# A change to a kernel

A Trainium2 kernel in raw Bass. Each change is traced through the code before it is run; then its result is given, and at the end why.

## The inputs

From the reference program:

~~~python
D_MODEL = 2048
BATCH = 1
SEQ = 256
DEPTH = 1
HEAD_DIM = 64
MIX_WIDTH = D_MODEL
SWA_WIDTH = 3 * MIX_WIDTH // 8
SWA_HEADS = SWA_WIDTH // HEAD_DIM
SWA_KV_HEADS = SWA_HEADS // 3
SWA_GROUP = SWA_HEADS // SWA_KV_HEADS
WINDOW = 128
SWA_BLOCK = 128
REL_BUCKETS = 32
REL_MAX_DIST = 128
GLA_WIDTH = 3 * MIX_WIDTH // 8
GLA_HEADS = 4
GLA_DV = GLA_WIDTH // GLA_HEADS
GLA_DK = GLA_DV // 2
GLA_LOWRANK = 16
GLA_CHUNK = 64
GATE_NORMALIZER = 16.0
GATE_LOG_MIN = -1.0
SB_WIDTH = MIX_WIDTH - SWA_WIDTH - GLA_WIDTH
SB_HEADS = SB_WIDTH // HEAD_DIM
SB_BLOCK = 128
D_FF = 4 * D_MODEL
RMS_EPS = 1e-6
NEG_INF = -1e30
PROJ_SIZES = (
    SWA_WIDTH, SWA_KV_HEADS * HEAD_DIM, SWA_KV_HEADS * HEAD_DIM,
    GLA_HEADS * GLA_DK, GLA_HEADS * GLA_DK, GLA_WIDTH, GLA_WIDTH, GLA_LOWRANK,
    SB_WIDTH, SB_WIDTH, SB_WIDTH,
)
PROJ_WIDTH = sum(PROJ_SIZES)
CTX_LEN = 256
GRID_W = 64
N_MIXERS = 3
MIXER_NA = 0
MIXER_GMLP = 1
MIXER_CONV = 2
NA_HEADS = 16
WIN_H = 8
WIN_W = 16
def setup_inputs(seed=0):
    out = dict(first_inputs(seed))
    for name, value in second_inputs(seed + 1).items():
        if name != "x":
            out[name + "_2"] = value
    return out
def setup_inputs(seed=0):
    import zlib
    import numpy as np
    out = dict(_drawn_inputs(seed))
    spreads = {}
    factors = {'swa_sinks': 4.052,
     'gla_gate_b': 4.154,
     'gla_norm': 3.685,
     'sb_out_norm': 2.789,
     'norm_mix_g_2': 8.0,
     'b_ada_2': 3.089,
     'na_q_g_2': 8.0,
     'na_k_g_2': 8.0,
     'na_rpb_2': 8.0,
     'ffn_conv_b_2': 27.274,
     'norm_ffn_g_2': 5.202}
    for name, (base, spread) in spreads.items():
        noise = np.random.default_rng([zlib.crc32(name.encode()), seed]).standard_normal(out[name].shape)
        drawn = base * np.exp(spread * noise) if base else spread * noise
        out[name] = __import__('jax').numpy.asarray(drawn.astype(out[name].dtype))
    for name, factor in factors.items():
        out[name] = (out[name] * factor).astype(out[name].dtype)
    return out
~~~

## The kernel

This version passes the check below. Parts that the changes do not touch are left out, as marked.

~~~python
import math
from contextlib import ExitStack, contextmanager
import numpy as np
import concourse.bass as bass
from concourse import mybir
F32 = mybir.dt.float32
F32R = mybir.dt.float32r
ACT = mybir.ActivationFunctionType
ALU = mybir.AluOpType
AXX = mybir.AxisListType.X
P = 128
S = 256
RT = S // P
D = 2048
KC = D // P
HD = 64
SWA_W = 768
DK, DV, LR, CH = 96, 192, 16, 64
SB_W = 512
NH, NHD = 16, 128
GRID, WIN_W = 64, 16
FFN = 5504
# ... lines 23 to 29 left out
PANELS_IN = [
# ... lines 31 to 35 left out
RING = 4
# ... lines 37 to 51 left out
NCONST = _at
def shape_constants():
# ... lines 54 to 65 left out
    first = np.clip(qc - WIN_W // 2, 0, GRID - WIN_W)
# ... lines 67 to 78 left out
C_ADAB, C_GATEB, C_CONV = 114, 210, 214
NCOLS = C_CONV + 4 * 2 * FC
# ... lines 81 to 85 left out
OT_AT = 5 * KC
FIRST_TERMS = {7: range(16, 19), 8: range(19, 23), 9: range(23, 27), 10: range(27, 30), 11: range(30, 32)}
class Steps:
    def __init__(self, eng, sem):
        self.eng, self.sem, self.n, self.turns = eng, sem, 0, []
    def mark(self, ins):
        ins.then_inc(self.sem, 1)
        self.n += 1
    def wait(self, back=0):
        value = self.n - back
        for var, per in self.turns:
            value = var * per + value
        self.eng.wait_ge(self.sem, value)
    def done(self, ins):
        self.mark(ins)
        self.wait()
# ... lines 102 to 112 left out
def program(nc, t, out):
    ctx = ExitStack()
    with ctx:
        def sb(name, shape, dt=F32):
            return ctx.enter_context(nc.sbuf_tensor(name, shape, dt))
        def sem(name):
            return ctx.enter_context(nc.semaphore(name))
# ... lines 120 to 131 left out
        cols = sb("cols", [P, NCOLS])
        mods = sb("mods", [P, 96])
# ... lines 134 to 144 left out
        with nc.sbuf_tensor("cst", [P, NCONST], F32) as cst, nc.sbuf_tensor("arena", [P, 17152], F32) as arena:
# ... lines 146 to 152 left out
        ps = ctx.enter_context(nc.psum_tensor("ps", [P, 8, 512], F32))
        G = [ps[:, 0:2, :], ps[:, 2:4, :]]
        Gf = [g.rearrange("p a b -> p (a b)") for g in G]
        X = [ps[:, 4 + b, :] for b in range(4)]
        Z = [ps[:, 4 * q:4 * q + 4, :] for q in range(2)]
        ADA_AT = [ps[:, 2 + 4 * b:4 + 4 * b, :].rearrange("p a b -> p (a b)")[:, 0:ADA_W] for b in range(2)]
        GD = [ps[:, 4 * q:4 * q + 2, :] for q in range(2)]
        X01 = ps[:, 4:6, :].rearrange("p a b -> p (a b)")
        def C(name):
            return cst[:, CONST[name][0]:CONST[name][1]]
        def area(first, *shape):
            n = int(np.prod(shape))
            v = arena[:, first:first + n]
            if len(shape) == 1:
                return v
            names = "abcd"[:len(shape)]
            return v.rearrange(f"p ({' '.join(names)}) -> p {' '.join(names)}",
                               **{names[i]: shape[i] for i in range(len(shape) - 1)})
        ident, ones = C("ident"), C("ones")
# ... lines 172 to 188 left out
        xs = area(0, RT, D)
# ... lines 190 to 196 left out
        nfin = area(11008, D)
        ctxr = area(13056, RT, D)
# ... lines 199 to 206 left out
        pT = area(8448, 2, 512)
        nsq = area(9472, 1024)
        nrs = area(10496, 1024)
# ... lines 210 to 217 stand in the diff
        cvt = area(6144, 1024)
        zz = [area(7168 + 1024 * q, 1024) for q in range(2)]
        negsink, sink = stat[:, 0:12], stat[:, 12:24]
        smax, snm, sden, ses = (stat[:, 24 + 24 * i:48 + 24 * i] for i in range(4))
        ssum, rstd = stat[:, 120:132], stat[:, 132:144]
        mss, mrs = stat[:, 144:156], stat[:, 156:168]
# ... lines 224 to 229 stand in the diff
        unit_used = sem("unit_used")
        drained = [sem("drained0"), sem("drained1")]
        act_step, dve_step, pool_step = sem("act_step"), sem("dve_step"), sem("pool_step")
# ... lines 233 to 239 left out
        ss_a, rstd_ok, turned, a_hi, a_lo = (sem(n) for n in ("ss_a", "rstd_ok", "turned", "a_hi", "a_lo"))
# ... lines 241 to 262 left out
        cond_ok, coef_ok = sem("cond_ok"), sem("coef_ok")
        eh_ok = sem("eh_ok")
        n_eh, n_s, n_t, n_nm, n_p, n_pn, n_tr, n_pt, n_o, n_oc = (sem("na_" + n) for n in
# ... lines 266 to 272 stand in the diff
        D0_IN, D1_IN = 10, 6
        D_OUT = (D0_IN + 2, D1_IN + 2)
        D_MLP = (D_OUT[0] + 16, D_OUT[1] + 16)
        D_NA = (D_MLP[0], D_MLP[1] + 8)
        D_WO = (D_NA[0] + 2, D_NA[1] + 2)
        D_F1 = (D_WO[0] + 12, D_WO[1] + 12)
# ... lines 279 to 299 left out
        def _(sp):
            def load(u0, j, dst, src):
                if not (isinstance(u0, int) and u0 + j < RING):
                    sp.wait_ge(lo_done, u0 + (j - RING + 1))
                sp.dma_start(dst, src).then_inc(raw_full[j % RING], 16)
            def wide(u0, j, w, src, kk=2):
                dst = raw[:, j % RING, :].rearrange("p (k n) -> p k n", n=512)[:, 0:kk, 0:w]
                load(u0, j, dst, src)
            x_rows = t["x"].rearrange("b (r p) d -> p (b r) d", p=P)
            sp.dma_start(ident, t["consts"][:, 0:P]).then_inc(ident_in, 16)
# ... lines 310 to 313 left out
            for n, (name, c0, w) in enumerate(PANELS_IN):
                for j in range(8):
                    u = 8 * n + j
                    if name == "BV0":
                        if u >= RING:
                            sp.wait_ge(lo_done, u - RING + 1)
                        dst = raw[:, j % RING, :].rearrange("p (k n) -> p k n", n=512)
                        sp.dma_start(dst[:, :, 0:LR], w_in[:, 2 * j:2 * j + 2, 3584:3600]).then_inc(lr_ok[j % RING], 16)
                        sp.dma_start(dst[:, :, LR:400], w_in[:, 2 * j:2 * j + 2, 2048:2432])\
# ... lines 323 to 327 left out
                    if u == 3:
                        sp.dma_start(cst[:, P:], t["consts"][:, P:]).then_inc(cst_in, 16)
# ... lines 330 to 360 left out
            with sp.Fori(1, 9) as i:
                for j in range(12):
                    first = (D, 0, 2 * D)[j // 4]
# ... lines 364 to 384 left out
            for j in range(16):
                c0 = 5120 + (j // 8) * FFN
# ... lines 387 to 396 left out
            for r in range(RT):
                sp.wait_ge(x_done, 4 + r)
                sp.dma_start(out_rows[:, r, 1536:D], x[:, r, 1536:D]).then_inc(stored, 16)
            sp.wait_ge(stored, 80)
        @block.gpsimd
        def _(pool):
# ... lines 403 to 406 left out
            pool.dma_start(sink, bass.AP(t["swa_sinks"].tensor, 0, [[0, P], [1, 12]])).then_inc(small_in, 16)
            pool.dma_start(gw[0:LR, :], t["gla_gate_w"][0]).then_inc(small_in, 16)
            own.wait()
# ... lines 410 to 433 left out
            pool.dma_start(bias_dram, bass.AP(bias_row.tensor, 0, [[0, P], [1, 12 * S]])).then_inc(ft_out, 16)
# ... lines 435 to 454 left out
            def ada_load(s, e, wait=True):
                if wait:
# ... lines 457 to 463 left out
            pool.dma_start(nfin, bass.AP(t["norm_final"].tensor, 0, [[0, P], [1, D]])).then_inc(nf_in, 16)
# ... lines 465 to 468 left out
            def turn(e, off):
                n = (3, 4, 5).index(e)
                pool.wait_ge(a_lo, TURN_AT[e] + 2)
                for at in range(1, 8):
                    pool.wait_ge(a_hi, TURN_AT[e] + 2 * at + 2)
                    pool.wait_ge(a_f, KC * n + 2 * at + 2)
                    k = slice(2 * at, 2 * at + 2)
                    pool.tensor_tensor(alo[:, k, off:off + S], turned_f[:, at % 2],
                                       ahi[:, k, off:off + S].bitcast(F32), ALU.subtract).then_inc(a_lo, 2)
            def turn_lo(e, at):
# ... lines 479 to 481 left out
                if e == 3:
                    for c in range(2):
                        pool.tensor_tensor(ctx_rows(1, 2 * at + c, 0, S), turned_c[:, at % 2, c],
                                           ctx_rows(0, 2 * at + c, 0, S).bitcast(F32), ALU.subtract).then_inc(a_lo, 1)
                else:
                    ks = slice(2 * at, 2 * at + 2)
                    pool.tensor_tensor(alo[:, ks, S:2 * S], turned_f[:, at % 2], ahi[:, ks, S:2 * S].bitcast(F32), ALU.subtract)\
                        .then_inc(a_lo, 2)
# ... lines 490 to 517 left out
            for c in range(14):
                pool.wait_ge(a_hi, OT_AT + c + 1)
                pool.tensor_tensor(alo[:, c, S:2 * S], oT[:, c, :], ahi[:, c, S:2 * S].bitcast(F32), ALU.subtract)\
                    .then_inc(a_lo, 1)
# ... lines 522 to 524 left out
        def _(act):
# ... lines 526 to 535 left out
            def split(u0, j, w=1024, extra=None):
# ... lines 537 to 545 left out
                act.activation(a, b, ACT.Copy).then_inc(hi_done, 1)
# ... lines 547 to 575 left out
            def evac_in(n):
# ... lines 577 to 585 left out
                elif name in ("BR0", "BR1", "BV0", "BV1"):
# ... lines 587 to 589 left out
                    c0 = 384 * int(name[2])
# ... lines 591 to 600 left out
            def swa(part, s):
# ... lines 602 to 611 left out
                elif part == "swa_b":
# ... lines 613 to 616 left out
                    act.activation(swp[:, s % 2, 0:k], X[2][:, 0:k], ACT.Copy).then_inc(w_pt, 1)
            def gla_a(n):
                if n == 0:
# ... lines 620 to 623 left out
                    own.wait()
# ... lines 625 to 635 left out
                if n == 1:
                    act.wait_ge(gla["turn"], 2)
                    for r in range(RT):
                        act.activation(kend[:, r, :], X[2 + r][:, 0:4 * DK], ACT.Copy).then_inc(gla["kend"], 1)
                if n in (2, 3):
# ... lines 641 to 643 left out
                    act.activation(m, ps[:, 4:6, 0:384], ACT.Copy).then_inc(gla["ic"], 1)
# ... lines 645 to 678 left out
            for m in range(8 * len(PANELS_IN)):
# ... lines 680 to 682 left out
                if n < len(PANELS_IN):
                    name, _, w = PANELS_IN[n]
# ... lines 685 to 725 left out
            def mlp_up(g):
                with own.loop(0, 2, 4) as i:
                    for j in range(4, 20):
# ... lines 729 to 734 left out
                        if j % 8 == 3:
# ... lines 736 to 739 left out
                            act.activation(ahi[:, bass.ds(i * 8 + 4 * q, 4), S:2 * S],
                                           sqr.rearrange("p (c t) -> p c t", t=S), ACT.Copy).then_inc(hid_a, 1)
# ... lines 742 to 756 left out
            act.activation(ctxr[:, 0, :], ctxr[:, 0, :], ACT.Copy, scale=rstd[:, 10:11]).then_inc(ctx_ok, 1)
            mlp_up(3)
            junk_a = X[2]
            def final_squares(n):
                cs = slice(512 * n, 512 * n + 512)
                act.wait_ge(drained[n % 2], D_MLP[n % 2] - 1 + n // 2)
# ... lines 763 to 767 left out
            def turn_step(e, at):
# ... lines 769 to 771 left out
                for c in range(2):
# ... lines 773 to 777 left out
                    else:
                        act.activation(own_rows(0, k, 0, S), z, ACT.Identity, scale=coefs[:, k:k + 1],
                                       bias=mods[:, k:k + 1]).then_inc(a_hi, 1)
# ... lines 781 to 786 left out
            cs3 = slice(1536, D)
# ... lines 788 to 793 left out
            def scale_piece(c, dst, src, by):
                cs = slice(512 * c, 512 * c + 512)
                act.activation(dst[:, 0, cs], src[:, 0, cs], ACT.Copy, scale=by).then_inc(xs_a, 1)
# ... lines 797 to 808 left out
            own.done(act.activation(frms[:, 2, :], fsum[:, 0:2], ACT.Ln, scale=1.0 / D, bias=EPS))
# ... lines 810 to 812 left out
            act.activation(ones_r[:, :], ones, ACT.Copy)
# ... lines 814 to 819 left out
            def attend_a(i, m, lag=0):
                if not lag:
                    attend_exp(i, m)
                if 1 <= m - lag <= 4:
                    T = m - 1 - lag
                    a = i * 4 + (T - 4)
                    act.wait_ge(n_tr, a + (1 + AHEAD))
                    act.wait_ge(n_o, a + (AHEAD - 1))
# ... lines 828 to 833 stand in the diff
                act.wait_ge(n_norm, i * 3 + ((1 if r == 2 else 0) + AHEAD))
                act.activation(v, X[2], ACT.Ln, scale=1.0 / NHD, bias=EPS).then_inc(n_rs, 1)
                act.wait_ge(n_rs, i * 6 + (2 * r + 1 + AHEAD))
                act.activation(v, v, ACT.Exp, scale=-0.5).then_inc(n_rs, 1)
            def na_turn(i, first):
                u0 = i * 12 + U_NA
                for m in range(12):
                    if not (first and m == 0):
                        split(u0, m + 3)
                    if m == 0 and not first:
                        act.wait_ge(unit_used, u0)
                        act.activation(vv, Gf[1].rearrange("p (c t) -> p c t", t=S), ACT.Copy).then_inc(drained[1], 1)
                    if not first:
                        attend_a(i, m)
                    if m == 4:
                        act.wait_ge(unit_used, u0 + 4)
                        act.activation(nsq, Gf[0], ACT.Square)
                        act.activation(nsq_hi[:, :], Gf[0], ACT.Square).then_inc(n_sqa, 1)
# ... lines 852 to 859 stand in the diff
                    if m == 8:
                        act.wait_ge(unit_used, u0 + 8)
                        act.activation(nsq[:, 0:512], X[0], ACT.Square)
# ... lines 863 to 868 stand in the diff
            def heads_hi(chunks):
                for c in chunks:
                    act.wait_ge(n_oc, AHEAD + (NH - 2 if c < NH - 2 else NH))
                    act.activation(ahi[:, c, S:2 * S], oT[:, c, :], ACT.Copy).then_inc(a_hi, 1)
            act.wait_ge(unit_used, U_WO)
            heads_hi(range(4))
            act.activation(vv, Gf[1].rearrange("p (c t) -> p c t", t=S), ACT.Copy).then_inc(drained[1], 1)
# ... lines 876 to 881 left out
                    heads_hi((2 * m + 4, 2 * m + 5))
            heads_hi((14, 15))
# ... lines 884 to 889 stand in the diff
                    for r in range(RT):
                        own.done(act.activation(junk_w, x[:, r, 512 * n:512 * n + 512], ACT.Square,
                                                accum_out=psq[:, r, n:n + 1]))
# ... lines 893 to 900 stand in the diff
            act.sem_inc(psq2_ok, 1)
            act.wait_ge(mean_ok, 1)
            own.done(act.activation(frms[:, 1, :], frms[:, 0, :], ACT.Ln, scale=1.0 / D, bias=EPS))
# ... lines 904 to 906 left out
            g_ffn, b_ffn = (lambda k: coefs[:, 32 + k:33 + k]), (lambda k: mods[:, 48 + k:49 + k])
# ... lines 908 to 920 left out
            def conv_copy(pair, q, nc_, used):
                act.wait_ge(unit_used, used)
                act.activation(zz[q][:, 0:S * nc_].rearrange("p (c t) -> p c t", t=S), Z[q][:, 0:nc_, S:2 * S], ACT.Copy)                    .then_inc(z_half, 1)
            def conv_a(pair, q, nc_, summed):
                act.wait_ge(drained[q], summed)
                dst = (held, cvt)[q]
                act.wait_ge(f_h, pair * 3 + AHEAD)
                for c in range(nc_):
                    at = C_CONV + q * FC + c
                    ins = act.activation(dst[:, S * c:S * c + S], zz[q][:, S * c:S * c + S], ACT.Identity,
                                         scale=cols[:, bass.ds(pair * 4 + (at + 4 * FC), 1)],
                                         bias=cols[:, bass.ds(pair * 4 + at, 1)])
# ... lines 933 to 937 left out
            def hidden_hi(pair, n_local, nc_, down):
                act.wait_ge(unit_used, down)
                act.wait_ge(f_h, pair * 3 + (AHEAD + 1))
                act.activation(ahi[:, bass.ds(n_local * 4, nc_), S:2 * S],
                               cvt[:, 0:S * nc_].rearrange("p (c t) -> p c t", t=S), ACT.Copy).then_inc(f_h, 1)
# ... lines 943 to 964 left out
        def _(dve):
# ... lines 966 to 977 left out
            def turn(e, off, gain, shift=None, order=range(8), at_=range(8)):
                for at in at_:
                    dve.wait_ge(a_hi, TURN_AT[e] + 2 * at + 2)
                    if shift and (at >= 2 or e == 4):
                        dve.wait_ge(a_lo, TURN_AT[e] + 2 * at - 2)
                    for c in range(2):
# ... lines 984 to 989 left out
                        else:
                            dve.scalar_tensor_tensor(out=alo[:, k, off:off + S], in0=z, scalar=gain(k), in1=hi,
                                                     op0=ALU.mult, op1=ALU.subtract).then_inc(a_lo, 1)
# ... lines 993 to 1003 left out
            dve.tensor_copy(cols[:, 0:16], Gf[1][:, 0:16]).then_inc(cols_ok, 1)
# ... lines 1005 to 1020 left out
            def evac_in(n):
                name = PANELS_IN[n][0]
                done, gf = drained[n % 2], Gf[n % 2]
# ... lines 1024 to 1035 left out
                nc_, dst = {"Q0": (3, sq_[:, 0:3, :]), "Q1": (3, sq_[:, 3:6, :]), "CQ": (4, cq), "CK": (4, ck)}[name]
                dve.tensor_tensor(dst, gf[:, 0:S * nc_].rearrange("p (c t) -> p c t", t=S),
                                  rb.unsqueeze(1).to_broadcast([P, nc_, S]), ALU.mult).then_inc(done, 1)
# ... lines 1039 to 1070 left out
            def gla_v(n):
                gd = gla
                if n in (0, 12):
# ... lines 1074 to 1080 left out
                    own.wait()
# ... lines 1082 to 1108 left out
                if n in (4, 5, 6):
                    c = n - 4
                    dve.wait_ge(gd["ds"], c + 1)
                    for h in range(4):
                        src = ps[0:DK, 6 + h // 2, DV * (h % 2):DV * (h % 2) + DV]
                        dst = state[0:DK, DV * h:DV * h + DV]
# ... lines 1115 to 1121 left out
                if n in (5, 6, 7):
# ... lines 1123 to 1127 left out
                    dve.tensor_tensor(m, m, ps[p0:p0 + CH, 4:6, 0:384], ALU.add).then_inc(gd["add"], 1)
# ... lines 1129 to 1145 left out
            def finish_v(part, n):
                a, b = ((0, SWA_W), (1536, D), (768, 1536))[n if part[:4] == "norm" else 2]
                if part == "norm_a":
# ... lines 1149 to 1166 left out
                    own.wait()
# ... lines 1168 to 1173 left out
                if part == "gate":
# ... lines 1175 to 1185 left out
                    own.wait()
# ... lines 1187 to 1192 left out
            for m in range(8 * len(PANELS_IN)):
                n, j = divmod(m + 3, 8)
                if m == 6:
                    dve.wait_ge(colT, 2)
                    dve.tensor_copy(cols[:, 16:C_CONV], Gf[1][:, 16:C_CONV]).then_inc(cols_ok, 1)
                    dve.tensor_copy(fT[0:12, :], Gf[1][0:12, S:2 * S]).then_inc(ft_ok, 1)
                    dve.tensor_copy(cols[:, C_CONV:NCOLS], Gf[1][:, 512:512 + NCOLS - C_CONV]).then_inc(cols_ok, 1)
# ... lines 1200 to 1229 left out
            def add_panel(n, q, used, done):
                dve.wait_ge(unit_used, used)
                v = x[:, :, 512 * n:512 * n + 512] if isinstance(n, int) else x[:, :, bass.ds(n * 512, 512)]
                dve.tensor_tensor(v, v, G[q], ALU.add).then_inc(done, 1)
# ... lines 1234 to 1265 left out
            def ada_slot(s, ks, cx):
                for k in ks:
# ... lines 1268 to 1271 left out
                    if k:
                        own.wait(1 if cx else 0)
                    own.mark(ada_term(s, k, piece, accL, 0, k == 0))
                    if cx:
                        if k:
                            own.wait(1)
                        own.mark(ada_term(s, k, piece, accC, 16, k == 0))
                    if k % 2 == 1:
                        own.wait()
# ... lines 1281 to 1315 left out
            def chunk_sums(dst, turned_, count, src, n, done):
                dve.wait_ge(turned_, count)
                dve.tensor_reduce(dst, src[:, 0:P * n].rearrange("p (c r) -> p c r", r=P), AXX, ALU.add).then_inc(done, 1)
            def final_product(n):
                cs = slice(512 * n, 512 * n + 512)
                if n == 2:
                    dve.wait_ge(a_lo, TURN_AT[4])
                dve.wait_ge(drained[n % 2], D_MLP[n % 2] - 1 + n // 2)
                dve.tensor_tensor(xs[:, :, cs], x[:, :, cs], nfin[:, cs].unsqueeze(1).to_broadcast([P, RT, 512]), ALU.mult)\
                    .then_inc(y_ok, 1)
            def turn_step(e, at):
                s = 8 * (e - 3) + at
                dve.wait_ge(a_hi, TURN_AT[3] + 2 * s + 2)
                if at >= 2:
                    dve.wait_ge(a_lo, TURN_AT[3] + 2 * s - 2)
# ... lines 1331 to 1344 left out
            own.mark(dve.tensor_tensor(mods[:, 0:32], mods[:, 0:32], cols[:, C_ADAB:C_ADAB + 32], ALU.add))
            own.done(dve.tensor_tensor(modc[:, 0:32], modc[:, 0:32], cols[:, C_ADAB:C_ADAB + 32], ALU.add))
            for v, o in ((mods, 0), (modc, 16)):
                dve.scalar_tensor_tensor(out=coefs[:, o:o + 16], in0=v[:, 16:32], scalar=1.0, in1=cols[:, 32:48],
# ... lines 1349 to 1356 left out
            cs3 = slice(1536, D)
# ... lines 1358 to 1363 left out
            own.done(dve.tensor_tensor_reduce(ps[:, 3, :], xs[:, 1, cs3], xs[:, 1, cs3], 1.0, 0.0, ALU.mult, ALU.add, fsq[:, 3, 3:4]))
            dve.wait_ge(fsq_ok, 1)
            own.done(dve.tensor_reduce(fsum[:, :], fsq[:, :, :], AXX, ALU.add))
            own.done(dve.tensor_scalar(frms[:, 0, :], fsum[:, 0:2], EPS / D, EPS * EPS, ALU.mult, ALU.add))
            dve.scalar_tensor_tensor(out=frms[:, 0, :], in0=fsum[:, 2:4], scalar=1.0 / D, in1=frms[:, 0, :],
                                     op0=ALU.mult, op1=ALU.add).then_inc(fvar_ok, 1)
            def scale_piece(c, dst, src, by):
                cs = slice(512 * c, 512 * c + 512)
                dve.tensor_scalar(dst[:, 1, cs], src[:, 1, cs], by, None, ALU.mult).then_inc(xs_v, 1)
# ... lines 1373 to 1390 left out
            def spread_early(m):
                if m in (1, 2):
# ... lines 1393 to 1405 stand in the diff
                    a = i * 4 + (m - 4)
                    hh, qb = m // 2, m % 2
# ... lines 1408 to 1413 left out
                    own.mark(dve.scalar_tensor_tensor(out=v[:, 0:S], in0=X[1][:, 0:S], scalar=NA_SCALE,
# ... lines 1415 to 1422 left out
                if m - lag in (3, 5):
                    hh = (m - lag - 3) // 2
                    dve.wait_ge(n_o, i * 4 + (m - lag - 5 + AHEAD))
                    dve.tensor_copy(oT[:, bass.ds(i * 2 + (hh - 2), 1), :], X[3][:, 0:S].unsqueeze(1)).then_inc(n_oc, 1)
            def norm(i, r):
                dve.wait_ge(n_rs, i * 6 + (2 * r + 2 + AHEAD))
                if r < 2:
                    dve.scalar_tensor_tensor(out=kT[:, r, :], in0=Gf[0][:, 512 * r:512 * r + 512], scalar=KG,
# ... lines 1431 to 1450 left out
            def ada_out(i, s):
                chunk_sums(mods[:, bass.ds(i * 6 + (45 + 3 * s), 3)], ada_mm, i * 2 + (ADA_N + s), (X[1], X[3])[s], 3, ada_col)
            def na_turn(i, first):
                u0 = i * 12 + U_NA
                for m in range(12):
                    if not (first and m == 0):
# ... lines 1457 to 1461 left out
                    if first:
# ... lines 1463 to 1471 left out
                    if m == 10:
                        norm(i, 2)
                        if not first:
# ... lines 1475 to 1485 left out
            dve.wait_ge(a_lo, OT_AT + 14)
            dve.wait_ge(a_hi, OT_AT + 16)
            dve.tensor_tensor(alo[:, 14:16, S:2 * S], oT[:, 14:16, :], f(ahi[:, 14:16, S:2 * S]), ALU.subtract)\
                .then_inc(a_lo, 2)
            def ffn_gate(j):
                if 11 <= j < 19:
                    ada_terms(8, range(2 * j - 22, 2 * j - 20))
                if j == 21:
                    ada_out(8, 0)
                    dve.wait_ge(ada_col, ADA_N + 16)
# ... lines 1496 to 1506 stand in the diff
                gg = gate[:, bass.ds(n * 512, 512)].unsqueeze(1).to_broadcast([P, RT, 512])
                v = x[:, :, bass.ds(n * 512, 512)]
# ... lines 1509 to 1512 left out
            def add_last(q, used, done):
                dve.wait_ge(unit_used, used)
                tt = tmp.rearrange("p (r n) -> p r n", r=RT)
                cs = slice(1536, D)
                own.mark(dve.tensor_tensor(tt[:, 0, :], G[q][:, 0, :], gb[:, cs], ALU.mult))
                dve.tensor_tensor(tt[:, 1, :], G[q][:, 1, :], gb[:, cs], ALU.mult).then_inc(done, 1)
                own.wait()
# ... lines 1520 to 1525 stand in the diff
                    n = j // 8 - 1
# ... lines 1527 to 1537 stand in the diff
            dve.wait_ge(coef_ok, 3)
# ... lines 1539 to 1546 stand in the diff
            turn(5, 0, g_ffn, b_ffn, at_=(1,))
            scale_piece(2, xs, x, frms[:, 1, 1:2])
            turn(5, 0, g_ffn, b_ffn, at_=(2,))
            scale_piece(3, xs, x, frms[:, 1, 1:2])
            turn(5, 0, g_ffn, b_ffn, at_=(3,))
            split(U_FFN, 3)
            for j in (4, 5):
# ... lines 1554 to 1559 stand in the diff
                for r in range(RT):
                    dve.wait_ge(*((half_rows, 1) if r == 0 else (unit_used, U_DOWN + 24)))
                    own.done(dve.tensor_tensor(tt[:, r, :], GD[1][:, r, :], gb2[:, cs], ALU.mult))
# ... lines 1563 to 1567 left out
            def conv_v(pair, q, nc_, summed):
                dst = (held, cvt)[q]
                dve.wait_ge(drained[q], summed)
                dve.wait_ge(f_a, pair * 3 + (1 + 2 * q))
                for tap in (0, 2):
                    for c in range(nc_):
                        z = zz[q][:, S * c:S * c + S]
                        v = dst[:, S * c:S * c + S]
                        w = cols[:, bass.ds(pair * 4 + (C_CONV + 2 * FC * (1 + tap) + q * FC + c), 1)]
# ... lines 1577 to 1586 left out
            def hidden_lo(pair, n_local, nc_):
                dve.wait_ge(f_h, pair * 3 + (AHEAD + 2))
                dst = (slice(None), bass.ds(n_local * 4, nc_), slice(S, 2 * S))
                rows_ = cvt[:, 0:S * nc_].rearrange("p (c t) -> p c t", t=S)
                dve.tensor_tensor(alo[dst], rows_, f(ahi[dst]), ALU.subtract).then_inc(f_h, 1)
# ... lines 1592 to 1601 left out
            with own.loop(0, 2, 12) as g:
                with own.loop(0, 4, 2) as n:
                    conv_pair(g * 4 + n, n, g * 96 + n * 16 + U_FFN, 4, [g * 6 + n + D_WO[q] for q in range(2)])
                with own.loop(0, 2, 2) as n:
                    for j in range(6, 22):
                        split(g * 96 + n * 16 + (U_FFN + 64), j)
                        if j % 8 == 3:
                            q = j // 8 - 1
                            add_gated(n * 2 + q, q, g * 96 + n * 16 + (U_FFN + 64 + 8 * q + 8), drained[q],
                                      g * 6 + n + (D_WO[q] + 4 + 1), gb2, GD)
# ... lines 1612 to 1614 left out
            for j in range(6, 24):
                split(U_DOWN, j)
                if j % 6 == 3:
                    n = j // 6 - 1
                    add_gated(n, n % 2, U_DOWN + 6 * n + 6, drained[n % 2], D_F1[n % 2] + 3 + n // 2 + 1, gb2, GD)
# ... lines 1620 to 1622 left out
        def _(pe):
# ... lines 1624 to 1678 left out
            def turn_rows(e, src, ready, order=range(8), at_=range(8)):
                for w in ready:
                    pe.wait_ge(*w)
                for at in at_:
                    if at >= 4 or e == 4:
                        pe.wait_ge(a_lo, TURN_AT[e] + 2 * (at - 4) + 2)
# ... lines 1685 to 1693 left out
            pe.transpose(Gf[1][:, 0:16], colrow[0:16, 0, :], ident[0:16, 0:16]).then_inc(colT, 1)
# ... lines 1695 to 1697 left out
            def other_columns():
# ... lines 1699 to 1709 left out
                pe.matmul(Gf[1][0:12, S:2 * S], relb[0:32, :], C("bucket")[0:32, :], start=True, stop=True).then_inc(colT, 1)
            def swa(part, s):
                n, c = divmod(s, 6)
                w = P if n == 0 else S
                if part == "swa_a":
                    if s == 0:
                        pe.wait_ge(drained[0], 6)
                        pe.wait_ge(drained[1], 1)
                        pe.wait_ge(a_lo, KC)
# ... lines 1719 to 1845 left out
            for m in range(8 * len(PANELS_IN)):
                n, j = divmod(m, 8)
                name, _, w = PANELS_IN[n]
# ... lines 1849 to 1854 left out
                if n == 0:
                    if j < 7:
                        first_steps(((0, 1, 2), (3, 4), (5,), (6,), (7,), (), ())[j])
                    pe.wait_ge(a_lo, 2 * j + 2)
# ... lines 1859 to 1886 left out
                if m == 13:
                    pe.wait_ge(dg_ok, 1)
                    pe.wait_ge(a_lo, KC)
                    pe.matmul(X[0][:, 0:S], ones, dg, start=True, stop=True).then_inc(rb_mm, 1)
# ... lines 1891 to 1895 left out
            for n in range(4):
                q = n % 2
                pe.wait_ge(drained[q], (D0_IN, D1_IN)[q] + n // 2)
                for j in range(8):
                    if n == 0 and j == RING:
                        finish_p("turn", 2)
                    if n == 0:
                        pe.wait_ge(a_lo, TURN_AT[1] + 2 * j + 2)
# ... lines 1904 to 1913 left out
            def ctx_step(at):
# ... lines 1915 to 1917 left out
                if at >= 2:
                    pe.wait_ge(a_lo, TURN_AT[3] + 2 * at - 2)
# ... lines 1920 to 1925 left out
            def mlp_turn(g, cx, first=False, last=False):
                for i in range(2):
                    for q in range(2):
# ... lines 1929 to 1933 left out
                        for j in range(8):
                            if i == 1 and q == 1 and j == 6:
                                ada_turn(accL, ADA_AT[0], [(ada_done, g * 16 + 8)], n=6)
                            if first and i == 0 and q == 0:
                                pe.wait_ge(a_lo, TURN_AT[2] + 2 * j + 2)
# ... lines 1939 to 1963 left out
            def own_steps(steps):
                for at in steps:
                    if at == 0:
                        pe.wait_ge(ada_col, ADA_N)
                    if at < 4:
                        pe.wait_ge(a_lo, TURN_AT[4])
                    else:
                        pe.wait_ge(a_lo, TURN_AT[4] + 2 * at - 6)
# ... lines 1972 to 1988 left out
            def first_keys():
                w = lambda m: (v[:, m % RING, :].rearrange("p (k n) -> p k n", n=256) for v in (whi, wlo))
                pe.wait_ge(drained[0], D_MLP[0])
                pe.wait_ge(a_lo, TURN_AT[4])
# ... lines 1993 to 1997 left out
                for m in range(4):
                    pe.wait_ge(a_lo, TURN_AT[4] + 4 * m + 4)
# ... lines 2000 to 2002 left out
            def attend_p(i, m, lag=0):
# ... lines 2004 to 2012 left out
                if 1 <= m - lag <= 4:
# ... lines 2014 to 2019 left out
                    for k in range(4):
                        ins = pe.transpose(X[2][:, P * k:P * k + P], pr[:, T % 2, P * k:P * k + P], ident)
                    ins.then_inc(n_tr, 1)
                if 2 <= m - lag <= 5:
# ... lines 2024 to 2027 left out
                    if T == 0:
                        pe.wait_ge(drained[1], i + D_MLP[1])
# ... lines 2030 to 2045 left out
            def na_turn(i, first):
                u0 = i * 12 + U_NA
                if first:
                    first_keys()
                for m in range(4 if first else 0, 12):
# ... lines 2051 to 2053 left out
                    if m == 0:
                        pe.wait_ge(n_norm, i * 3 + (AHEAD - 1))
                    if m == 4:
# ... lines 2057 to 2064 stand in the diff
                        st, sp_ = k == 0, k == KC - 1
                        if part == 0 and sp_:
                            for c in range(2):
                                cs = slice(P * c, P * c + P)
                                for rows_, at in ((own_rows, 0), (ctx_rows, S)):
                                    for y, (a, b) in enumerate(terms(wh[:, kk, cs], wl[:, kk, cs], rows_(0, k, 0, S),
                                                                     rows_(1, k, 0, S), True)):
                                        ins = pe.matmul(G[0][:, c, at:at + S], a, b, start=False, stop=y == 2,
                                                        skip_group_check=True)
                        elif part == 0:
                            for c in range(2):
                                cs = slice(P * c, P * c + P)
                                for y, (a, b) in enumerate(terms(wh[:, kk, cs], wl[:, kk, cs], both[:, 0, 512 * k + S:512 * k + 3 * S],
                                                                 both[:, 1, 512 * k + S:512 * k + 3 * S], True)):
                                    ins = pe.matmul(G[0][:, c, :], a, b, start=st and y == 0, stop=False, skip_group_check=True)
                        elif part == 1:
                            for c in range(2):
                                cs = slice(P * c, P * c + P)
                                for y, (a, b) in enumerate(terms(wh[:, kk, cs], wl[:, kk, cs], own_rows(0, k, 0, S), own_rows(1, k, 0, S), True)):
                                    ins = pe.matmul(X[0][:, S * c:S * c + S], a, b, start=st and y == 0 and c == 0,
                                                    stop=sp_ and y == 2, skip_group_check=True)
                        else:
                            for r in range(4):
                                rows_ = ctx_rows if r >= 2 else own_rows
                                for y, (a, b) in enumerate(terms(wh[:, kk, :], wl[:, kk, :], rows_(0, k, P * (r % 2), P),
                                                                 rows_(1, k, P * (r % 2), P), False)):
# ... lines 2091 to 2103 stand in the diff
                        second_slot(i)
                    if m in (6, 7):
                        norm_sums(i, m - 6)
                    if m == 9 and not first:
# ... lines 2108 to 2115 left out
            for n in range(4):
                q = n % 2
                pe.wait_ge(drained[q], n // 2 + D_NA[q])
                for j in range(8):
                    if n == 0:
                        pe.wait_ge(a_lo, OT_AT + 2 * j + 2)
                    unit_rows(U_WO, 8 * n + j, q, 2 * j, S)
                    if n == 0 and j < 6:
# ... lines 2124 to 2133 stand in the diff
            def pair_units(u0, nc_, count, first=False):
                for q in range(2):
                    pe.wait_ge(drained[q], count(q))
                    for j in range(8):
                        if first and q == 0:
# ... lines 2139 to 2145 stand in the diff
                    pair_units(U_FFN, 4, lambda q: D_WO[q], True)
                with pe.Fori(1 if first else 0, 4) as n:
                    pair_units(g * 96 + n * 16 + U_FFN, 4, lambda q: g * 6 + n + D_WO[q])
                with pe.Fori(0, 2) as n:
                    for q in range(2):
                        pe.wait_ge(drained[q], g * 6 + n + (D_WO[q] + 4))
# ... lines 2152 to 2178 left out
def kernel(**inputs):
# ... lines 2180 to 2183 left out
    for name in _INS + ["consts"]:
        a = shape_constants() if name == "consts" else np.ascontiguousarray(inputs[name])
        arrays[f"in_{name}"] = a
        tensors[name] = nc.dram_tensor(f"in_{name}", a.shape, mybir.dt.from_np(a.dtype), kind="ExternalInput").ap()
    out = nc.dram_tensor("out_x", (1, S, D), F32, kind="ExternalOutput").ap()
    program(nc, tensors, out)
    return run_bass_kernel_spmd(nc, [arrays], core_ids=[0]).results[0]["out_x"]
~~~

## The check

Each version is built for the chip and then run in the instruction-level simulator with its race detector on. The run must end, and the outputs must be finite and agree with the reference within bounds. A version can fail by a data race, a semaphore race, a deadlock, NaN or inf, wrong values, a read of memory that it has not written, or a refusal by the build. The simulator fills memory that was never written with NaN and refuses most reads of bytes that still belong to an earlier tile. The race detector takes semaphore waits and drains, with what follows from them, as order. Queue order serves between TensorE's matmuls and transposes, except in the row-tile case below; on another engine it does not order a compute instruction's write after an earlier compute instruction's read, whatever the distance. It also counts as data races, when nothing orders them, two engines on one PSUM bank and 32-partition quadrant, reads included; two matmuls from different row tiles of one tiling mode into one bank and quadrant; and two Pool instructions in which different Q7 cores both read or both write the same 16 partitions, the cores being counted from each operand's start partition. A wait on an engine's compute instruction covers its earlier compute instructions. Most reads of SBUF or PSUM bytes last written under another tensor's name are refused, padding included.

## Change 1, to the kernel above

~~~diff
--- before.py
+++ after.py
@@ -210,8 +210,7 @@
         ada2 = area(11520, 2, 4, TAIL_W)
         acc2 = area(14592, TAIL_W)
         gb = area(14976, D)
-        gdiag = area(4096, D)
-        gdiag2, gb2 = area(9472, D), area(11520, D)
+        gb2 = area(11520, D)
         turned_f, turned_c = area(8448, 2, 2, S), area(3072, 2, 2, S)
         tmp = area(4096, 1024)
         held = area(5120, 1024)
@@ -224,6 +223,7 @@
         bias_row = nc.dram_tensor("swa_bias_row", [12, S], F32, kind="Internal").ap()
         bias_dram = nc.dram_tensor("swa_bias_scratch", [P, 12 * S], F32, kind="Internal").ap()
         tab_dram = nc.dram_tensor("na_table_scratch", [112, P], F32, kind="Internal").ap()
+        gate_dram = nc.dram_tensor("gate_rows", [2, D], F32, kind="Internal").ap()
         eb_dram = nc.dram_tensor("na_bias_scratch", [P, 16 * 384], F32, kind="Internal").ap()
         raw_full = [sem(f"raw_full{i}") for i in range(RING)]
         hi_done, lo_done = sem("hi_done"), sem("lo_done")
@@ -266,7 +266,7 @@
             ("bias", "scores", "logits", "max", "exp", "probs", "turned", "pt", "pv", "out"))
         n_sq, n_nsum, n_rs, n_norm = (sem("na_" + n) for n in ("sq", "nsum", "rs", "norm"))
         n_sqa = sem("na_squares")
-        gb_mm, gb_ok, gb_rd = sem("gb_mm"), sem("gb_ok"), sem("gb_rd")
+        gb_ok, gate_out, gate_in = sem("gb_ok"), sem("gate_out"), [sem(f"gate_in{i}") for i in range(2)]
         x_done, stored, half_rows = sem("x_done"), sem("stored"), sem("half_rows")
         z_half, mlp_half_ok = sem("z_half"), sem("mlp_half_ok")
         f_a, f_v, f_h = sem("f_a"), sem("f_v"), sem("f_h")
@@ -828,6 +828,14 @@
                     act.activation(pT[:, T % 2, :], X[2], ACT.Copy).then_inc(n_pt, 1)
                 if lag:
                     attend_exp(i, m)
+            def gate_column(n):
+                act.wait_ge(gb_ok, n + 1)
+                c0 = (32, 80)[n]
+                act.dma_start(gate_dram[n].rearrange("(c p) -> p c", p=P), mods[:, c0:c0 + KC],
+                              allow_slow_non_contiguous=True).then_inc(gate_out, 16)
+            def gate_row(n, dst):
+                act.wait_ge(gate_out, 16 * n + 16)
+                act.dma_start(dst, bass.AP(gate_dram.tensor, n * D, [[0, P], [1, D]])).then_inc(gate_in[n], 16)
             def inv_rms(i, r):
                 v = nrs[:, 512 * (r % 2):512 * (r % 2) + 512]
                 act.wait_ge(n_nsum, i * 3 + (r + 1))
@@ -852,8 +860,7 @@
                     if m == 6:
                         if first:
                             act.wait_ge(x2_ok, 1)
-                            act.wait_ge(gb_mm, 1)
-                            act.activation(gb[:, 1024:D], Gf[1], ACT.Copy).then_inc(gb_rd, 1)
+                            gate_column(0)
                         inv_rms(i, 0)
                     if m == 7:
                         inv_rms(i, 1)
@@ -863,6 +870,8 @@
                         act.activation(nsq_hi[:, 0:512], X[0], ACT.Square).then_inc(n_sqa, 1)
                     if m == 10:
                         inv_rms(i, 2)
+                    if m == 11 and first:
+                        gate_row(0, gb)
             na_turn(0, True)
             with act.Fori(1, 8) as i:
                 na_turn(i, False)
@@ -884,6 +893,10 @@
             junk_w = area(7424, 512)
             for j in range(10, 35):
                 split(U_WO, j)
+                if j == 23:
+                    gate_column(1)
+                if j == 28:
+                    gate_row(1, gb2)
                 if j % 8 == 1 and j > 9:
                     n = j // 8 - 2
                     act.wait_ge(x4_ok, n + 1)
@@ -893,8 +906,6 @@
             act.wait_ge(x4_ok, 3)
             for r in range(RT):
                 own.done(act.activation(junk_w, x[:, r, 1024:1536], ACT.Square, accum_out=psq[:, r, 2:3]))
-            act.wait_ge(gb_mm, 2)
-            act.activation(gb2[:, 0:512], ps[:, 0, :], ACT.Copy).then_inc(gb_rd, 1)
             for r in range(RT):
                 act.wait_ge(x4_ok, 4 + r)
                 own.done(act.activation(junk_w, x[:, r, 1536:D], ACT.Square, accum_out=psq[:, r, 3:4]))
@@ -1393,13 +1404,8 @@
                     residual_row(m - 1)
                 if m == 3:
                     dve.wait_ge(ada_col, ADA_N)
-                    own.done(dve.tensor_tensor(mods[:, 32:48], mods[:, 32:48], cols[:, C_ADAB + 32:C_ADAB + 48], ALU.add))
-                    dve.tensor_tensor(gdiag.rearrange("p (c n) -> p c n", n=P), ident.unsqueeze(1).to_broadcast([P, KC, P]),
-                                      mods[:, 32:48].unsqueeze(2).to_broadcast([P, KC, P]), ALU.mult).then_inc(gb_ok, 1)
-                if m == 6:
-                    dve.wait_ge(gb_mm, 1)
-                    for b in range(2):
-                        dve.tensor_copy(gb[:, 512 * b:512 * b + 512], X[1 + 2 * b]).then_inc(gb_rd, 1)
+                    dve.tensor_tensor(mods[:, 32:48], mods[:, 32:48], cols[:, C_ADAB + 32:C_ADAB + 48], ALU.add)\
+                        .then_inc(gb_ok, 1)
             KG, QG = cols[:, R_KG:R_KG + 1], cols[:, R_QG:R_QG + 1]
             def attend_v(i, m, lag=0):
                 if m < 4:
@@ -1496,11 +1502,6 @@
                     own.done(dve.tensor_tensor(mods[:, 48:96], mods[:, 48:96], cols[:, C_ADAB + 48:C_ADAB + 96], ALU.add))
                     dve.scalar_tensor_tensor(out=coefs[:, 32:48], in0=mods[:, 64:80], scalar=1.0, in1=cols[:, 48:64],
                                              op0=ALU.add, op1=ALU.mult).then_inc(coef_ok, 1)
-                if 22 <= j < 26:
-                    b = j - 22
-                    for c in range(4 * b, 4 * b + 4):
-                        own.mark(dve.tensor_scalar(gdiag2[:, P * c:P * c + P], ident, mods[:, 80 + c:81 + c], None, ALU.mult))
-                    own.wait()
                     dve.sem_inc(gb_ok, 1)
             def add_gated(n, q, used, done, count, gate, acc=G):
                 dve.wait_ge(unit_used, used)
@@ -1520,6 +1521,7 @@
                 dve.tensor_tensor(x[:, 0, cs], x[:, 0, cs], tt[:, 0, :], ALU.add).then_inc(x4_ok, 1)
                 dve.wait_ge(done, D_WO[q])
                 dve.tensor_tensor(x[:, 1, cs], x[:, 1, cs], tt[:, 1, :], ALU.add).then_inc(x4_ok, 1)
+            dve.wait_ge(gate_in[0], 16)
             for j in range(10, 35):
                 split(U_WO, j)
                 if j % 8 == 3:
@@ -1527,11 +1529,7 @@
                     add_gated(n, n % 2, U_WO + 8 * n + 8, drained[n % 2], D_NA[n % 2] + n // 2 + 1, gb)
                     dve.sem_inc(x4_ok, 1)
                 ffn_gate(j)
-            def gate_copy(b):
-                dve.wait_ge(gb_mm, b + 2)
-                dve.tensor_copy(gb2[:, 512 * b:512 * b + 512], ps[:, b, :]).then_inc(gb_rd, 1)
             add_last(1, U_WO + 32, drained[1])
-            gate_copy(1)
             dve.wait_ge(psq2_ok, 1)
             dve.tensor_reduce(frms[:, 0, :], psq[:, :, :], AXX, ALU.add).then_inc(mean_ok, 1)
             dve.wait_ge(rms_ok, 1)
@@ -1539,8 +1537,6 @@
             g_ffn, b_ffn = (lambda k: coefs[:, 32 + k:33 + k]), (lambda k: mods[:, 48 + k:49 + k])
             scale_piece(0, xs, x, frms[:, 1, 1:2])
             scale_piece(1, xs, x, frms[:, 1, 1:2])
-            gate_copy(2)
-            gate_copy(3)
             turn(5, 0, g_ffn, b_ffn, at_=(0,))
             dve.wait_ge(a_f, 2 * KC + 2)
             dve.tensor_tensor(alo[:, 0:2, 0:S], turned_f[:, 0], f(ahi[:, 0:2, 0:S]), ALU.subtract).then_inc(a_lo, 2)
@@ -1554,6 +1550,7 @@
                 turn(5, 0, g_ffn, b_ffn, at_=(j,))
                 split(U_FFN, j)
             turn(5, 0, g_ffn, b_ffn, at_=(6, 7))
+            dve.wait_ge(gate_in[1], 16)
             def add_halves():
                 tt = tmp.rearrange("p (r n) -> p r n", r=RT)
                 cs = slice(1536, D)
@@ -2057,8 +2054,6 @@
                         pe.wait_ge(n_norm, i * 3 + AHEAD)
                     if m == 8:
                         pe.wait_ge(drained[1], i + D_MLP[1])
-                        if first:
-                            pe.wait_ge(gb_rd, 3)
                     pe.wait_ge(lo_done, u0 + (m + 1))
                     for kk in range(4):
                         k = 4 * j + kk
@@ -2091,13 +2086,6 @@
                                     ins = pe.matmul(Gf[1][:, S * r:S * r + S], a, b, start=st and y == 0 and r % 2 == 0,
                                                     stop=sp_ and y == 2, skip_group_check=True)
                     ins.then_inc(unit_used, 1)
-                    if first and m == 5:
-                        pe.wait_ge(gb_ok, 1)
-                        pe.wait_ge(a_lo, OT_AT)
-                        pe.wait_ge(drained[1], D_MLP[1])
-                        for b, bank in enumerate((X[1], X[3], G[1][:, 0, :], G[1][:, 1, :])):
-                            ins = pe.matmul(bank, ones, gdiag[:, 512 * b:512 * b + 512], start=True, stop=True)
-                        ins.then_inc(gb_mm, 1)
                     if not first:
                         attend_p(i, m)
                     if m == 0:
@@ -2124,10 +2112,9 @@
                         attend_p(8, j + 1, 1)
                     if 8 * n + j == 17:
                         ada_turn(acc3, X[1], [(ada_done, 128)])
-            for b in range(4):
-                pe.wait_ge(drained[b // 2], D_WO[b // 2])
-                pe.wait_ge(gb_ok, b + 2)
-                pe.matmul(ps[:, b, :], ones, gdiag2[:, 512 * b:512 * b + 512], start=True, stop=True).then_inc(gb_mm, 1)
+            pe.wait_ge(drained[0], D_WO[0])
+            for _ in range(7):
+                pe.matmul(ps[:, 0, 0:320], ones, cst[:, 0:320], start=True, stop=True)
             def ffn_steps(steps):
                 for at in steps:
                     turn_rows(5, xs, [(xs_a, 4 + at // 2 + 1), (xs_v, 4 + at // 2 + 1)], at_=(at,))
@@ -2139,7 +2126,7 @@
                             if j in (0, 1, 2, 3):
                                 ffn_steps(((0, 1, 2, 3), (4,), (5,), (6, 7))[j])
                             pe.wait_ge(a_lo, TURN_AT[5] + 2 * j + 2)
-                            pe.wait_ge(gb_rd, 7)
+                            pe.wait_ge(drained[1], D_WO[1])
                         unit_merged(u0, 8 * q + j, q, nc_, 2 * j)
             def ffn_group(g, first):
                 if first:
~~~

### Trace

1. Hunks in order.
 - Areas: `gdiag` (4096..6144) and `gdiag2` (9472..11520) go; `gb2` stays at 11520..13568 and `gb` at 14976..17024.
 - DRAM: `gate_dram` [2, 2048] is added.
 - Semaphores: `gb_mm`, `gb_rd` go; `gate_out`, `gate_in[0..1]` come.
 - ScalarE: `gate_column` (mods to DRAM) and `gate_row` (DRAM to `gb`/`gb2`) are added at m 6 and 11 of the first turn and j 23 and 28 of the WO loop. Two PSUM copies go.
 - VectorE: diagonal builds and PSUM copies go. `gb_ok` is incremented at m 3 and at j 21. Waits on `gate_in[0]` and `gate_in[1]` are added.
 - TensorE: the broadcast matmuls go. Seven matmuls into bank 0 columns 0:320 come. `gb_rd` waits become one `drained[1]` wait.

2. Is the column-to-row mapping right? `gate_dram[n].rearrange("(c p) -> p c", p=P)` sends mods[p, c0+c] to element 128c+p. The old `gdiag` put mods[p, 32+c] at diagonal p of block c, and the ones matmul gave column 128c+p that value. c0 is 32 then 80, matching the old `mods[:, 32:48]` and `mods[:, 80 + c:81 + c]`. `bass.AP(gate_dram.tensor, n * D, [[0, P], [1, D]])` reads row n for all partitions, offset 0 then 2048. Values agree, without any matmul rounding.

3. Is mods final when the first DMA reads it? At m 3 VectorE waits `ada_col` and adds the bias with `.then_inc(gb_ok, 1)`, attached to the engine instruction. ScalarE waits `gb_ok` 1 before `act.dma_start`. The later write `mods[:, 48:96]` and `ada_out` writes (i=1 starts at column 51, i=8 s=0 covers 93..95) stay off 32..47. The dropped `own.done` leaves no printed VectorE reader of 32..47 unguarded.

4. Does the second `gb_ok` really sit under `if j == 21`? After the removal, `dve.sem_inc(gb_ok, 1)` has the indentation of that branch's body, so it fires once, giving 2. A bare `sem_inc` is no completion signal by itself, since the Trainium skill (PSUM) says sequencer operations wait only for dispatch. The mods add is `own.done(...)`, which waits for completion before it. Only the `coefs` operation may still be in flight, and the DMA does not read coefs. Columns 80:96 are therefore ready.

5. DMA round trip. The column DMA adds 16 to `gate_out`; `gate_row(0)` waits 16 and `gate_row(1)` waits 32. The second column DMA is issued at j 23, after ScalarE has passed the 16 wait at m 11, so the two are never in flight together and 32 means both landed. That meets the Trainium skill's DMA page, which requires the full count before a dependent DMA. Each row has its own `gate_in`, target 16, so no other increment can meet the wait.

6. Write of `gb` at m 11: who last touched 14976..17024? `ctxr` spans 13056..17152. It was scaled by ScalarE with `ctx_ok`, and turned by TensorE. ScalarE has waited `unit_used` u0+8 at m 8, which covers all earlier TensorE transposes, and those followed the scaling. VectorE's share precedes its m 3 increment of `gb_ok`. `acc2` starts at 14592 and `gb` at 14976, with `ada2` ending at 14592; if TAIL_W is 384, as those bounds imply, nothing overlaps. Readers are `add_gated(..., gb)` and `add_last`, all behind `dve.wait_ge(gate_in[0], 16)`.

7. Write of `gb2` at j 28 overlaps `ada2` (11520..14592). Could a read of `ada2` be pending? `ada_terms(8, ...)` runs for j 11..18, k 0..15, and VectorE's `own.done` at j 21 covers them. The chain `gb_ok` 2, column DMA, `gate_out` 32, row DMA orders the write after them. `nfin` (11008..13056) was used in the earlier product, and `nrs` ends at 11520. The ada loads landed before their terms. Later Pool loads would be in left-out lines, but k 15 is the last term printed. Readers `add_halves` and the gated adds come after `dve.wait_ge(gate_in[1], 16)`.

8. Deadlock? At m 6 ScalarE waits on VectorE m 3; the old path waited on the same increment through TensorE. At j 23 ScalarE waits for VectorE j 21, which needs ScalarE's split 21 (issued) and `ada_mm` from TensorE after unit 17. That unit needs splits through 17, and its `ada_turn` needs `ada_done` 128 from VectorE j 18. Unit 16 needs `drained[0]` from j 11. All lie behind ScalarE j 23. At j 28 only a DMA is awaited. VectorE's `gate_in` waits have their issuer earlier on ScalarE, which needs nothing past those points. No cycle.

9. Waits removed with the m 5 block on TensorE: `gb_ok` 1, `a_lo` OT_AT, `drained[1]` D_MLP[1]. `first_keys` waits `a_lo` TURN_AT[4]+16 at its fourth trip; OT_AT is 80, five turns of 16, so the bounds seem equal. m 8 still waits `drained[1]`, i + D_MLP[1] with i=0, before `Gf[1]` is written. The `gb_rd` 3 wait guarded readers that no longer exist. On VectorE the lost `gb_mm` wait is replaced for `norm` by `n_rs`, which follows TensorE's `norm_sums` at m 6 and 7.

10. The seven matmuls: `pe.matmul(ps[:, 0, 0:320], ones, cst[:, 0:320], start=True, stop=True)`. 320 fp32 is 1280 bytes, inside one 2 KiB bank; output is PSUM, operands fp32 SBUF, as the removed `ones`-by-fp32 matmuls were. Bank 0's last reader is the VectorE add of panel 2, covered by `drained[0]` D_WO[0]. Is cst still valid? `ident` is columns 0:128 and was used by transposes throughout; `ones` was used at this very place. Columns out to 320 came from `cst[:, P:]`, loaded by DMA early on. The body after the `with` that holds cst is left out, so whether any column is later overlaid is not printed. Their sums are never read; bank 0 is next written by `unit_merged`, in queue order on TensorE.

11. Bank 2 and 3 readiness for the first FFN pair. `Z[0]` covers banks 0..3. `pe.wait_ge(drained[1], D_WO[1])` stands before every first `unit_merged` with q 0. D_WO[1] is D_NA[1]+2, met by panel 1 and by `add_last`'s second multiply, which covers the first. `ffn_steps` now runs ahead of that wait; could its transposes hit a bank still being read? `turn_rows` waits `xs_v`, incremented by `scale_piece` on VectorE after `add_last`, and `xs_a`. Both cover the `ada_out` read of X[1] and the panel reads, so the lost `gb_ok` waits are made up.

12. Removed ScalarE and VectorE waits on `gb_mm` 2..5: do writes to xs now run ahead of TensorE reads? `add_last` waits `unit_used` U_WO+32, and ScalarE gets that through `x4_ok` and `mean_ok`. Covered.

13. Legality: a scattered 4-byte column store, 2048 elements, 128 per engine plus completion, is far below 65,535 descriptors per engine; `allow_slow_non_contiguous=True` names the slow form. The mods operand takes partitions from dim 0. One more semaphore is negligible.

14. Weighing: no fault was found. The riskiest access is the DMA into `gb2` over `ada2`, closed by `act.wait_ge(gate_out, 16 * n + 16)` behind `gb_ok` 2. The residual doubt is the unprinted fate of `cst` columns 256..320. The forecast is a pass.

Verdict before the run: it passes the check (chance of passing: 79 in 100).

### Result

The version passed the check. It also gave the right result on a Trainium2 chip.

## Why change 1 passed

A near version failed with a data race:

~~~text
RaceCondition: Single-core race (core 0)
READ(arena) without proper synchronization with prior op WRITE(arena) that updates gate_in1 to 16, but this READ only waited on gate_in1 >= 0. The prior op is SDMA packets on HWDGE queue of Activation (qActDynamicHW) engines 0,1,2,3,4,5,6,7,8,9,10,11,12,13,14,15 (#9 on engine 0).
Prior Instruction I-3575 : ACT DMACopy wait:S[gate_out]>=32 out=[dt.float32@arena_set+11520:[[17152, 128], [1, 2048]]] in=[dt.float32@gate_rows_set+2048:[[0, 128], [1, 2048]]] queue=qActDynamicHW mode=Copy oob_is_err=True cce_op=AluOpType.bypass single_packet=False ant_dge_precooked=True  update:S[gate_in1]+=16
[cut]
~~~

From that version to this one:

~~~diff
--- before.py
+++ after.py
@@ -1551,4 +1551,5 @@
                 split(U_FFN, j)
             turn(5, 0, g_ffn, b_ffn, at_=(6, 7))
+            dve.wait_ge(gate_in[1], 16)
             def add_halves():
                 tt = tmp.rearrange("p (r n) -> p r n", r=RT)
~~~

The easiest place to break is the second gate row. `gate_row(1, gb2)` issues a DMA on ScalarE's queue that writes `gb2`, and VectorE multiplies by `gb2` much later, in `add_gated(..., gb2, GD)` and `add_halves`. That DMA's completion increments only `gate_in[1]`, and in this kernel no other wait orders its data before those reads. `dve.wait_ge(gate_in[1], 16)`, after the last `turn(5, ...)`, is the line that does.

The near version differs by exactly that line. Its message names the prior write: a DMA waiting `S[gate_out]>=32`, writing `arena_set+11520`, 2048 elements on 128 partitions, with `gate_in1` as its update. That is `gate_row(1, gb2)`. The reader had only `gate_in1 >= 0`. The printed part of the message does not name the reading instruction; it is likely a VectorE multiply by `gb2`.

Before the change, engine copies filled `gb2` and counted in `gb_rd`. TensorE waited `gb_rd` 7 before the first FFN units, whose `unit_used` VectorE awaits later.

The rule comes from the message and the Trainium skill's DMA page: data has landed only at the full completion count. The other links hold likewise: `gb_ok` before each column store, `gate_out` 16 and 32 before the row loads, `gate_in[0]` before `gb` is read. The chip run also gave the right result.

The trace in hindsight. The forecast was right. Step 7 decided it, placing the `gb2` readers after `dve.wait_ge(gate_in[1], 16)`; step 5 established the separate row semaphores. Step 14 ranked the write over `ada2` as riskiest, while the near run broke on the read of `gb2`. Step 6 took TAIL_W as 384 from the area bounds, step 9 took OT_AT as equal to the last turn's count, and step 10 left `cst` columns up to 320 open because lines are left out; the pass settles that these do no harm in this version.

To carry over. When a buffer that engine copies filled is loaded by DMA instead, check that each consuming engine is ordered behind that DMA's completion before its first read, for example by a wait for that DMA's own semaphore at its full count, or for an increment that another engine makes after such a wait; the semaphore the DMA itself waited on does not cover the data it brings.
